# A change to a kernel

A Trainium2 kernel in raw Bass. Each change is traced through the code before it is run; then its result is given, and at the end why.

## The inputs

From the reference program:

~~~python
D_MODEL = 1024
BATCH = 1
SEQ = 512
DEPTH = 2
CTX_LEN = 256
GRID_W = 64
N_EVEN = (DEPTH + 1) // 2
N_ODD = DEPTH // 2
N_ADA = 9
D_FF = 2816
HY_WIDTH = 512
RG_WIDTH = 512
EV_IN = 3 * HY_WIDTH + 2 * RG_WIDTH
EV_MIX = HY_WIDTH + RG_WIDTH
HY_SHORT = 3
HY_EMB = 33
HY_BANDS = (HY_EMB - 1) // 2
HY_FILT_HIDDEN = 64
HY_TARGET = 1e-2
HY_DECAY_PCT_SHORT = 0.3
HY_DECAY_PCT_LONG = 1.5
HY_MAX_DECAY = math.log(HY_TARGET) / HY_DECAY_PCT_SHORT
HY_MIN_DECAY = math.log(HY_TARGET) / HY_DECAY_PCT_LONG
HY_SHIFT = 0.05
RG_CONV = 4
RG_PAD_L = 2
RG_PAD_R = 1
RG_BLOCKS = 8
RG_BLOCK_DIM = RG_WIDTH // RG_BLOCKS
RG_C = 8.0
MLA_HEADS = 16
MLA_Q_LORA = 768
MLA_KV_LORA = 256
MLA_NOPE = 64
MLA_ROPE = 32
MLA_V = 64
MLA_IN = MLA_Q_LORA + MLA_KV_LORA + MLA_ROPE
MLA_SCALE = (MLA_NOPE + MLA_ROPE) ** -0.5
ROPE_AXIS_PAIRS = MLA_ROPE // 4
ROPE_BASE = 10000.0
Q_BLOCK = 128
ALPHA = (2.0 * DEPTH) ** 0.25
BETA = (8.0 * DEPTH) ** -0.25
LN_EPS = 1e-6
RMS_EPS = 1e-6
~~~

The reference program's inputs, by name, type and shape:

~~~text
x: float32 [1, 512, 1024]
c: float32 [1, 1024]
ctx: float32 [1, 256, 1024]
c_ctx: float32 [1024]
ada_w: float32 [2, 1024, 9216]
ada_b: float32 [2, 9216]
ln_g: float32 [2, 3, 1024]
ln_b: float32 [2, 3, 1024]
ffn_w_in: float32 [2, 2, 1024, 5632]
ffn_w_out: float32 [2, 2, 2816, 1024]
ev_w_in: float32 [1, 1024, 2560]
ev_w_out: float32 [1, 1024, 1024]
hy_conv_w: float32 [1, 3, 1536]
hy_conv_b: float32 [1, 1536]
hy_filt_w1: float32 [1, 33, 64]
hy_filt_b1: float32 [1, 64]
hy_filt_w2: float32 [1, 64, 64]
hy_filt_b2: float32 [1, 64]
hy_filt_w3: float32 [1, 64, 1024]
hy_sin_freq: float32 [1, 2, 64]
hy_bias: float32 [1, 512]
rg_conv_w: float32 [1, 4, 512]
rg_conv_b: float32 [1, 512]
rg_a_w: float32 [1, 2, 8, 64, 64]
rg_a_b: float32 [1, 2, 512]
rg_x_w: float32 [1, 2, 8, 64, 64]
rg_x_b: float32 [1, 2, 512]
rg_lambda: float32 [1, 2, 512]
mla_w_in: float32 [1, 1024, 1056]
mla_q_norm: float32 [1, 768]
mla_kv_norm: float32 [1, 256]
mla_w_q_up: float32 [1, 768, 1536]
mla_w_kv_up: float32 [1, 256, 2048]
mla_w_out: float32 [1, 1024, 1024]
~~~

## The kernel

This version passes the check below. Parts that the changes do not touch are left out, as marked.

~~~python
import math
from contextlib import ExitStack
import numpy as np
import concourse.bass as bass
from concourse import mybir
P = 128
D = 1024
KC = D // P
LAT, CTX = 512, 256
TOK = LAT + CTX
SEGS = ((0, LAT), (LAT, CTX))
HALF = TOK // 2
# ... lines 13 to 16 left out
FI = FC // 2
# ... lines 18 to 26 left out
HY = 512
# ... lines 28 to 33 left out
TB = TOK // P
LB, CB_ = LAT // P, CTX // P
# ... lines 36 to 54 left out
    at = 0
# ... lines 56 to 62 left out
def constants():
    out = {}
    feats, win = [], []
    deltas = np.abs(np.linspace(math.log(1e-2) / 1.5, math.log(1e-2) / 0.3, HY))
    for name, L in (("l", LAT), ("c", CTX)):
# ... lines 68 to 75 left out
        feats.append(np.concatenate([t[:, None], np.cos(ang), -np.sin(ang)], -1))
        win.append(np.exp(-t[:, None] * deltas[None, :]) + 0.05)
    out["feats"] = np.concatenate(feats).T
    win = np.concatenate(win).reshape(TB, P, HY)
    winb = win.copy()
    winb[0, 0] = winb[LB, 0] = 0.0
# ... lines 82 to 90 left out
VROWS = vec_rows()
VT = -(-VROWS // P)
def vec_pieces():
    pieces = []
    for name, (at, rows) in VEC.items():
        done = 0
        while done < rows:
            t, r = (at + done) // P, (at + done) % P
            n = min(rows - done, P - r)
            pieces.append((name, done, t, r, n))
            done += n
    return pieces
def build(nc, A, out):
# ... lines 104 to 108 left out
    def sb(name, shape, dt=F32, at=None):
        size = 4 * int(np.prod(shape[1:]))
        if at is None:
            at = free[0]
            free[0] += -(-size // 32) * 32
        assert at + size <= 229344, (name, at + size - 229344)
        return nc.alloc_sbuf_tensor_at(name, list(shape), dt, offset=at)
    X = sb("X", [P, KC, TOK])
    h_at = free[0]
    HHI = sb("HHI", [P, KC, TOK], F32R)
    HLO = sb("HLO", [P, KC, TOK], F32R)
    SQ = sb("SQ", [P, KC, TOK], F32, at=h_at)
    RAW = [sb(f"RAW{s}", [P, 1024]) for s in range(2)]
    w_at = free[0]
    WHI = {s: sb(f"WHI{s}", [P, 2048], F32R) for s in "AB"}
    WLO = {s: sb(f"WLO{s}", [P, 2048], F32R) for s in "AB"}
    r1 = free[0]
# ... lines 126 to 133 left out
    r1_end = free[0]
    VECS = sb("VECS", [P, VT * P])
# ... lines 136 to 142 left out
    ID = sb("ID", [P, P])
# ... lines 144 to 149 left out
    r2 = free[0]
# ... lines 151 to 153 left out
    def region(start, end):
        at = [start]
        def place(name, shape, dt=F32):
            size = -(-4 * int(np.prod(shape[1:])) // 32) * 32
            t = sb(name, shape, dt, at=at[0])
            at[0] += size
            assert at[0] <= end, (name, at[0] - end)
            return t
        return place
    WSH = sb("WSH", [P, 8, 512], F32R, at=w_at)
    WSL = sb("WSL", [P, 8, 512], F32R, at=w_at + 16384)
    P1 = sb("P1", [P, HALF], F32, at=w_at + 7 * 2048)
    U3 = sb("U3", [P, HALF], F32, at=w_at + 16384 + 7 * 2048)
    place = region(r2 + 17408, TOP)
    TH_ = {n: [place(f"TH{n}{k}", [P, 2, HALF], F32R) for k in range(2)] for n in (1, 2)}
    TL_ = {n: [place(f"TL{n}{k}", [P, 2, HALF], F32R) for k in range(2)] for n in (1, 2)}
    TL_[3] = [place("TL30", [P, 2, HALF], F32R)]
    TM_ = {n: [sb(f"TM{n}{k}", [P, 2, HALF], F32, at=r2 + 17408 + 3072 * (4 + 2 * (n - 1) + k)) for k in range(2)]
           for n in (1, 2)}
    TM_[3] = [sb("TM30", [P, 2, HALF], F32, at=r2 + 17408 + 3072 * 8), sb("TM31", [P, 2, HALF], F32, at=r1 + 34816 + 6144)]
    HL32 = sb("HL32", [P, KC, TOK], F32, at=h_at + 24576)
    place = region(r1 + 34816, r1_end)
    TH_[3] = [place(f"TH3{k}", [P, 2, HALF], F32R) for k in range(2)]
    TL_[3].append(place("TL31", [P, 2, HALF], F32R))
    place = region(w_at, r1 + 16384)
    XIN = place("XIN", [P, TB, D])
    VIN = place("VIN", [P, VT, P])
    FEATS = place("FEATS", [HY_EMB, TOK])
    FW1 = place("FW1", [HY_EMB, FH])
    FW2 = place("FW2", [FH, FH])
    FW3 = place("FW3", [FH, 2 * HY])
    KOUT = place("KOUT", [P, 2, 2, HY])
    place = region(h_at, h_at + 49152)
    FILT = place("FILT", [P, TB, 2, HY])
    FWDL = place("FWDL", [P, LB, LB, 2, P])
    FWDC = place("FWDC", [P, CB_, CB_, 2, P])
    place = region(r1 + 16384, r1_end)
    WINT = place("WINT", [P, TB, 2, HY])
    place = region(r2 + 17408, TOP)
    FZ = place("FZ", [FH, TOK])
    FN = place("FN", [FH, TOK])
    FS = place("FS", [FH, TOK])
    HF_ = place("HF_", [P, 2, HY])
    place = region(r1, r1_end)
    PAD = [place(f"PAD{n}", [P, PADW]) for n in range(3)]
    XC = place("XC", [P, HC, GT_])
    GATED = place("GATED", [P, HC, GT_])
    T_ = [place(f"RT{n}", [P, GT_]) for n in range(3)]
    BD = [place("BD0", [P, 2, P])]
    place = region(r2, TOP)
    U = place("U", [P, HC, GT_])
# ... lines 205 to 207 left out
    BD.append(place("BD1", [P, 2, P]))
    place = region(w_at, r1)
    UTL = place("UTL", [P, LB, HY])
    YL = [place("YL0", [P, LB, HY])]
    UTC = place("UTC", [P, CB_, HY])
    YC0 = place("YC0", [P, CB_, HY])
    YC1 = [sb(f"YC1{n}", [P, HY], F32, at=h_at + 24576 * n + 10240) for n in range(CB_)]
    YL.append(place("YL1", [P, LB, HY]))
    ISLAB = [RAW[1]] + [sb(f"ISLAB{n}", [P, 1024], F32, at=r2 + 2 * 12320 + 4096 * n) for n in range(LB)]
    SLAB, KFS, TMP = [], [], []
    for n in range(2):
        place = region(h_at + 24576 * n, h_at + 24576 * n + 12288)
        SLAB.append(place(f"SLAB{n}", [P, 1024]))
        KFS.append(place(f"KFS{n}", [P, 2, HY]))
        TMP.append(place(f"TMP{n}", [P, HY]))
    place = region(r2, TOP)
# ... lines 224 to 227 left out
    WVL = sb("WVL", [P, KVC, MH * VD], F32R, at=r2 + 9216)
# ... lines 229 to 232 left out
    place = region(r1, r1_end)
# ... lines 234 to 237 left out
    WVH = sb("WVH", [P, KVC, MH * VD], F32R, at=w_at)
    PAIRS = MH // 2
    VALL = sb("VALL", [P, PAIRS, 2, TB, 2, VD], F32R, at=h_at)
    OHI = [sb(f"OHI{i}", [P, LAT], F32R, at=h_at + 6144 * i) for i in range(PAIRS)]
    OLO = [sb(f"OLO{i}", [P, LAT], F32R, at=h_at + 6144 * i + 2048) for i in range(PAIRS)]
    WQH, WQL = [], []
    place = region(w_at - 8192, w_at)
    for t, name in ((WQH, "WQH0"), (WQL, "WQL0")):
        t.append(place(name, [P, QC_, P], F32R))
    WKH, WKL = (place(f"WK{n}", [P, KVC, P], F32R) for n in "HL")
    place = region(w_at + 16384, w_at + 24576)
    for t, name in ((WQH, "WQH1"), (WQL, "WQL1")):
        t.append(place(name, [P, QC_, P], F32R))
    QT = [None, place("QT1", [P, LAT])]
    place = region(w_at + 8192, w_at + 16384)
    KH = [place(f"KH{z}", [P, TOK], F32R) for z in range(2)]
    TMPO = [place(f"TMPO{z}", [VD, CTX]) for z in range(2)]
    place = region(w_at + 24576, r1)
    KLO = [place(f"KL{z}", [P, TOK], F32R) for z in range(2)]
    O32 = [place("O320", [P, LAT])] + [sb(f"O32{i}", [P, LAT], F32, at=h_at + 6144 * (i - 1) + 4096) for i in range(1, PAIRS)]
    place = region(r2 + 4096, TOP)
    PTH = [place(f"PTH{z}", [P, TB, 2 * P], F32R) for z in range(2)]
    PTL = [place(f"PTL{z}", [P, TB, 2 * P], F32R) for z in range(2)]
# ... lines 261 to 266 left out
    SQ4 = [sb(f"SQ4{m}", [P, CTX], F32, at=h_at + 6144 * m + 4096) for m in range(KC)]
    OUT = sb("OUT", [P, LAT // P, D], F32, at=h_at)
    KF = nc.dram_tensor("filter_spectra", (LB + CB_, P, 2, HY), F32, kind="Internal").ap()
    PSALL = nc.alloc_psum_tensor("PSALL", [P, 8, 512], F32)
    PS = [PSALL[:, b, :] for b in range(8)]
    vin_in, xin_in = sem("vin_in"), sem("xin_in")
    const_ok = sem("const_ok")
    tr_done, tr_taken = sem("tr_done"), sem("tr_taken")
# ... lines 275 to 287 left out
        sem(f"ln_{n}") for n in ("add", "sum", "var", "mu", "cen", "sq", "std", "rstd", "n", "h32", "x"))
    flt_in, tab_in, kf_out = sem("flt_in"), sem("tab_in"), [sem(f"kf_out{n}") for n in range(2)]
    f_pe, f_sin, f_dve, f_win, f_filt, f_spec = (sem(f"f_{n}") for n in ("pe", "sin", "dve", "win", "filt", "spec"))
# ... lines 291 to 298 left out
    inv_in = [sem(f"inv_in{n}") for n in range(1 + LB)]
# ... lines 300 to 317 left out
    count = dict(q=0, A=0, B=0, W=0, evac=0, g=0, gB=0, gs=0, ln=0, h=0, tr=0, ada=0, taken=0)
    class Counts:
        def __init__(self, q, A, B, W, evac, g, gB, gs, ln, h, tr, ada, taken):
            self.q, self.A, self.B, self.W, self.evac, self.g = q, A, B, W, evac, g
            self.gB, self.gs, self.ln, self.h, self.tr, self.ada, self.taken = gB, gs, ln, h, tr, ada, taken
    plan = {}
    def stage(name, **steps):
        plan[name] = Counts(**count)
# ... lines 326 to 360 left out
    NF = LB + CB_
# ... lines 362 to 406 left out
    def blocks_of(part):
        H = (HHI, HLO)[part]
        T = (TH_, TL_)[part]
# ... lines 410 to 434 left out
    def h_slot(name, a, m):
# ... lines 436 to 440 left out
        first = h + KC * a
# ... lines 442 to 448 left out
        return PS[STAT_BANKS[name][a if name in HALVED else s]][:, 0:n]
    FIN_TILES = [(2 * a + t, half) for a in range(2) for half in range(2) for t in range(2)]
    def squares_at(name, a, m):
        lo, n, _ = part(name, a)
# ... lines 453 to 455 left out
    def _(sp):
# ... lines 457 to 473 left out
        for name, first, t, r, n in vec_pieces():
            sp.dma_start(VIN[r:r + n, t, :], rows[name][first:first + n, :]).then_inc(vin_in, 16)
# ... lines 476 to 479 left out
        for t in range(LAT // P):
            sp.dma_start(XIN[:, t, :], A["x"][0, t * P:(t + 1) * P, :]).then_inc(xin_in, 16)
        for t in range(CTX // P):
            sp.dma_start(XIN[:, LAT // P + t, :], A["ctx"][0, t * P:(t + 1) * P, :]).then_inc(xin_in, 16)
        sp.dma_start(WINT[:, :, :, :], A["win"]).then_inc(tab_in, 16)
        for b in range(LB):
            sp.dma_start(FWDL[:, b, :, :, :], A["fwd_l"][b]).then_inc(tab_in, 16)
        for b in range(CB_):
            sp.dma_start(FWDC[:, b, :, :, :], A["fwd_c"][b]).then_inc(tab_in, 16)
# ... lines 489 to 546 left out
        for n in range(2):
            sp.wait_ge(kf_out[n], 16 * NF // 2)
# ... lines 549 to 588 left out
        for n, at in enumerate(MLA_COLS):
# ... lines 590 to 628 left out
    def _(pool):
        pool.memset(ID[:, :], 0.0).then_inc(const_ok, 1)
# ... lines 631 to 702 left out
        def weights_low(h):
# ... lines 704 to 707 left out
            for src, at, n, to in MAIN[h % 2]:
                parts.append((WRAW[h % 2][:, :, src:src + n], hi[:, :, to:to + n], lo[:, :, to:to + n]))
# ... lines 710 to 784 left out
    def _(act):
        act.wait_ge(tr_taken, VT)
# ... lines 787 to 791 left out
        for n, name in enumerate(("c", "c_ctx")):
            at, rows = VEC[name]
            act.activation(SC[:, :, n], VECS[:, at:at + rows], ACT.Silu).then_inc(cond_ok, 1)
        def ada_take(n):
            act.wait_ge(ada_sum, n + 1)
# ... lines 797 to 806 stand in the diff
                if n >= 2 and v == 0:
                    act.wait_ge(kf_out[n % 2], 16 * (n // 2))
                act.activation(KOUT[:, n % 2, v, :], PS[4 + 2 * (n % 2) + v][:, :], ACT.Copy).then_inc(f_spec, 1)
            act.wait_ge(f_spec, 2 * (n + 1))
            act.dma_start(KF[n], KOUT[:, n % 2, :, :]).then_inc(kf_out[n % 2], 16)
        def h_make(j, name, a, m):
            lo, n, s = part(name, a)
            h32, free = h_slot(name, a, m)
            if free:
                act.wait_ge(h_lo, free)
            act.activation(h32, X[:, m, lo:lo + n], ACT.Identity, bias=CB[:, j, m, s:s + 1],
                           scale=CG[:, j, m, s:s + 1]).then_inc(ln_h32, 1)
            act.wait_ge(ln_h32, plan[name].h + KC * a + m + 1)
            act.activation(HHI[:, m, lo:lo + n], h32, ACT.Copy).then_inc(h_hi, 1)
        def split_hi(slot, half, q, i, wait_pe):
# ... lines 822 to 824 left out
            act.activation(WHI[slot][:, 1024 * half:1024 * half + 1024], RAW[raw_slot(q)][:, :],
                           ACT.Copy).then_inc(hi_done, 1)
        def ffn(name, S, ada, nxt):
# ... lines 828 to 834 left out
            def silus(slot, i):
# ... lines 836 to 838 left out
                for s in range(S):
                    lo, n = SEGS[s]
# ... lines 841 to 843 left out
            def body(i, last=False, ada=False):
# ... lines 845 to 848 left out
                for slot, d, half, j in ffn_halves(last)[2:]:
                    if ada and slot == "W" and half == 0:
                        ada_take(p.ada + i - 1)
# ... lines 852 to 865 left out
            for e, s in enumerate(ORDER[2]):
                lo, n = SEGS[s]
# ... lines 868 to 872 left out
        def wide(name, ada, nxt):
            p = plan[name]
            blk = BLOCKS[name]
            def silu_classic(slot, i):
# ... lines 877 to 879 left out
                for s in range(2):
                    lo, n = SEGS[s]
# ... lines 882 to 884 left out
            def gate_hi(slot, i):
                act.wait_ge(mul[slot], p.gs + 2 * (i + 1))
                act.wait_ge(pe["W"], p.W + 2 * KC * i)
                act.activation(GHI[slot][:, :], GM[slot][:, :], ACT.Copy).then_inc(ghi[slot], 1)
            def first_copy(slot, i):
# ... lines 890 to 892 left out
                act.activation(P1[:, :], PS[0 if slot == "A" else 3][:, 0:HALF], ACT.Copy).then_inc(g_p1, 1)
# ... lines 894 to 901 left out
            def raw_hi(n, q, i, taken):
                act.wait_ge(raw_in[raw_slot(q)], raw_value(q, i))
                act.wait_ge(*taken)
                act.activation(WSH[:, 0:2, :], RAW[raw_slot(q)][:, :].rearrange("p (a n) -> p a n", a=2),
                               ACT.Copy).then_inc(g_hi, 1)
            def mix_hi(n, count, place, raw, cols, taken):
                act.wait_ge(g_mix, 4 * n + count)
                act.wait_ge(*taken)
                return act.activation(WSH[:, place, :], raw[:, 512 * cols:512 * cols + 512], ACT.Copy)
            def second_hi(n, q, i, taken):
                act.wait_ge(raw_in[raw_slot(q + 1)], raw_value(q + 1, i))
                act.wait_ge(*taken)
                act.activation(WSH[:, 6, :], RAW[raw_slot(q + 1)][:, 512:1024], ACT.Copy).then_inc(g_hi, 1)
            def unit(slot, i, rows, q, ada=False):
# ... lines 916 to 918 left out
                first, second = RAW[raw_slot(q)], RAW[raw_slot(q + 1)]
# ... lines 920 to 923 left out
                mix_hi(n, 1, 2, first, 0, (g_pe, 5 * v + 4)).then_inc(g_hi, 1)
                mix_hi(n, 2, 3, second, 0, (g_pe, 5 * v + 5)).then_inc(g_hi, 1)
                second_hi(n, q, i, (pe[slot], used + 1))
                silu_second(slot, i)
                mix_hi(n, 3, 4, second, 1, (g_pe, 5 * v + 2)).then_inc(g_hi, 1)
                if ada:
                    ada_take(p.ada + i - 1)
                mix_hi(n, 4, 5, first, 1, (pe[slot], used + 2)).then_inc(hi_done, 2)
# ... lines 932 to 937 left out
            def t_high(dst, src, count):
                act.wait_ge(t_mix, 28 * blk + count)
                act.activation(dst, src, ACT.Copy).then_inc(t_hi, 1)
# ... lines 941 to 959 left out
            first, second = RAW[raw_slot(q)], RAW[raw_slot(q + 1)]
            raw_hi(n, q, 1, (pe["A"], p.A + 4))
            mix_hi(n, 1, 2, first, 0, (pe["A"], p.A + 4)).then_inc(g_hi, 1)
            mix_hi(n, 2, 3, second, 0, (pe["A"], p.A + 4)).then_inc(g_hi, 1)
            silu_classic("B", 1)
            second_hi(n, q, 1, (pe["B"], p.B + 4))
            mix_hi(n, 3, 4, second, 1, (pe["B"], p.B + 4)).then_inc(g_hi, 1)
            mix_hi(n, 4, 5, first, 1, (pe["B"], p.B + 4)).then_inc(hi_done, 2)
# ... lines 968 to 1006 left out
        def layernorm(name, S, j, nxt):
            p = plan[name]
            def mean(a):
                lo, n, _ = part(name, a)
                act.wait_ge(ln_sum, p.ln + a + 1)
                act.activation(MU[:, lo:lo + n], stat_bank(name, a), ACT.Copy, scale=1.0 / D).then_inc(ln_mu, 1)
            def square(a, m):
                lo, n, _ = part(name, a)
                act.wait_ge(ln_cen, KC * (p.ln + a) + m + 1)
                act.activation(squares_at(name, a, m), X[:, m, lo:lo + n], ACT.Square).then_inc(ln_sq, 1)
# ... lines 1017 to 1032 left out
            def h(a, m):
                act.wait_ge(ln_n, KC * (p.ln + a) + m + 1)
                h_make(j, name, a, m)
# ... lines 1036 to 1061 left out
        def even_mixer():
# ... lines 1063 to 1094 left out
            for u in range(10):
# ... lines 1096 to 1100 left out
                for half in range(2):
                    if u < HC and half == 1:
                        dst.append(None)
                    else:
                        dst.append(pad)
# ... lines 1106 to 1108 left out
                if u == 9:
                    for t in range(TB):
                        act.wait_ge(ut_pe, t + 1)
                        act.activation(ut_tile(t), PS[t % 3][:, :], ACT.Copy).then_inc(ut_ok, 1)
                for s in range(2):
                    for half in range(2):
# ... lines 1115 to 1119 left out
                        else:
# ... lines 1121 to 1123 left out
                            act.activation(PAD[k % 3][:, LAG + lo:LAG + lo + n], src, ACT.Copy).then_inc(mx_taken, 1)
# ... lines 1125 to 1127 left out
                    decays(u - 1)
            act.wait_ge(inv_pe, HC)
            ev_split("ev_out", 0, 3)
            act.wait_ge(inv_pe, 2 * HC)
            ev_split("ev_out", 1, 3)
            ev_split("ev_out", 2, 3)
# ... lines 1134 to 1148 stand in the diff
        wide("ffn0", N_ADA - ADA_FIRST, "ev_in")
        layernorm("ln0", 2, 1, "ev_in")
        even_mixer()
        layernorm("ln1", 2, 2, "ffn1")
        wide("ffn1", N_ADA, "ffn2")
        layernorm("ln2", 2, 3, "ffn2")
        wide("ffn2", 0, "mla_in")
        layernorm("ln3", 2, 4, "mla_in")
        def odd_mixer():
# ... lines 1158 to 1179 left out
            def values(t):
                act.wait_ge(v_pe, t + 1)
                act.activation(VALL[:, 4 * (t % 2):4 * (t % 2) + 4, :, t // 2, 0, :],
                               PS[V_BANKS[t % 4]][:, :].rearrange("p (i z n) -> p i z n", i=4, z=2), ACT.Copy).then_inc(v_th, 1)
            in_split(2)
            act.wait_ge(pe["A"], p.A + 3)
            for s in range(2):
                lo, n = SEGS[s]
                for half in range(2):
                    src = PS[half][:, 0:LAT] if s == 0 else PS[2][:, CTX * half:CTX * half + CTX]
                    act.activation(KV[:, half, lo:lo + n], src, ACT.Copy).then_inc(m_taken, 1)
            in_split(3)
            for e, (T, chunks, lo, n, rs, width) in enumerate(RMS):
                act.wait_ge(m_taken, 2 * e + 2)
                for c in range(chunks):
                    square(KVC * e + c, T[:, c, lo:lo + n], n)
            act.wait_ge(pe["B"], p.B + 2)
            act.activation(KRT[NOPE:QD, LAT:TOK], PS[5][0:ROPE, 0:CTX], ACT.Copy).then_inc(m_taken, 1)
            in_split(4)
            queries_in(2)
            for e, (T, chunks, lo, n, rs, width) in enumerate(RMS):
# ... lines 1201 to 1203 left out
            for to in (0, ROPE, QD):
                act.activation(KRT[to:to + ROPE, :], KRT[NOPE:QD, :], ACT.Copy).then_inc(krp, 1)
            for e, (T, chunks, lo, n, rs, width) in enumerate(RMS):
                for c in range(chunks):
                    act.wait_ge(mr_n, e * KVC + c + 1)
                    act.activation(KVH[:, c, lo:lo + n], T[:, c, lo:lo + n], ACT.Copy).then_inc(mr_hi, 1)
            queries_in(3)
            act.wait_ge(v_in, 16 * KVC)
            act.activation(WVH[:, :, :], VRAW[:, :, :], ACT.Copy).then_inc(v_hi, 1)
            queries_in(4)
            act.wait_ge(krp, 5)
            act.activation(KH[0][NOPE:P, :], KRT[NOPE:P, :], ACT.Copy).then_inc(krp, 1)
            act.activation(KH[1][0:NOPE, :], KRT[0:NOPE, :], ACT.Copy).then_inc(krp, 1)
            def weights_main(h):
# ... lines 1218 to 1220 left out
                for src, _, n, to in MAIN[h % 2]:
                    x = act.activation(WQH[h % 2][:, :, to:to + n], WRAW[h % 2][:, :, src:src + n], ACT.Copy)
                x.then_inc(wq_main, 1)
            def keys_take(i, piece):
                lo, n = SEGS[piece]
# ... lines 1226 to 1228 left out
                act.activation(K32[:, lo:lo + n], PS[7][:, 0:n], ACT.Copy).then_inc(k_ev, 1)
            def keys_high(h):
# ... lines 1231 to 1234 left out
                act.activation(KH[h % 2][rows, :], K32[rows, :], ACT.Copy).then_inc(k_hi, 1)
# ... lines 1236 to 1241 left out
            def turned(g):
# ... lines 1243 to 1245 left out
                act.activation(PTH[(g // 2) % 2][:, :, P * (g % 2):P * (g % 2) + P], TR_, ACT.Copy).then_inc(pt_hi, 1)
            def out_low(e):
# ... lines 1248 to 1250 left out
                act.activation(TMPO[e % 2][:, :], PS[6][VD:P, CTX * (e % 2):CTX * (e % 2) + CTX], ACT.Copy).then_inc(o_tmp, 1)
            def heads_high(i):
                act.wait_ge(o_add, 4 * i + 4)
                act.activation(OHI[i][:, :], O32[i][:, :], ACT.Copy).then_inc(och_hi, 1)
# ... lines 1255 to 1273 left out
            for t in range(7, 2 * TB):
# ... lines 1275 to 1315 left out
        def result(a, m):
# ... lines 1317 to 1319 left out
            act.activation(X[:, m, tok], X[:, m, tok], ACT.Identity, bias=VECS[:, row:row + 1], scale=1.0).then_inc(fin_x, 1)
        def result_out(e):
            t, half = FIN_TILES[e]
            act.wait_ge(fin_tr, e + 1)
            act.activation(OUT[:, t, 512 * half:512 * half + 512], PS[2 + e % 4][:, :], ACT.Copy).then_inc(fin_cp, 1)
# ... lines 1325 to 1335 left out
            result_out(e)
    @block.vector
    def _(dve):
        dve.memset(AG[:, 0, :], ALPHA).then_inc(coef_ok, 1)
        dve.memset(AB[:, 0, :], 0.0).then_inc(coef_ok, 1)
# ... lines 1341 to 1354 stand in the diff
        C3 = TURN - C1 - C2
        MAGIC = 1.5 * 2.0 ** 23
        PI = float(np.nextafter(np.float32(math.pi), np.float32(0)))
        nf = [0]
        def fl(ins):
# ... lines 1360 to 1363 left out
        for n in range(2):
            dve.wait_ge(f_pe, n + 1)
            for s in range(2):
                lo, w = SEGS[s]
# ... lines 1368 to 1374 left out
        def mod_take(n, t, bank=4):
            dve.wait_ge(ada_tr, n + 1)
            at = VEC["ada_b"][0]
            dve.tensor_tensor(
                MOD[:, bass.ds(KC * t, KC), :].rearrange("p (j q) v -> p j q v", q=2),
                PS[bank][:, 0:2 * P].rearrange("p (q j c) -> p j q c", q=2, j=4)[:, :, :, 0:2],
                VECS[:, bass.ds(at + KC * t, KC)].rearrange("p (j q) -> p j q", q=2).unsqueeze(3).broadcast_to([P, 4, 2, 2]),
                ALU.add).then_inc(mod_ok, 1)
# ... lines 1383 to 1387 left out
        def next_unit(name, slot):
            q = plan[name].q + 2 * "AB".index(slot)
            if name == "mla_in" and slot == "B":
                dve.wait_ge(hi_done, q + 1)
                raw = RAW[raw_slot(q)]
                for (src, hi), (_, lo) in zip(KR_PARTS(raw, WHI["B"]), KR_PARTS(raw, WLO["B"])):
                    x = dve.tensor_tensor(lo, src, hi.bitcast(F32), ALU.subtract)
                x.then_inc(lo_done, 1)
# ... lines 1396 to 1406 stand in the diff
            for v in range(2):
                dve.tensor_tensor(HF_[:, v, :], PS[4 + 2 * (t % 2) + v][:, :], WINT[:, t, v, :], ALU.mult).then_inc(f_win, 1)
# ... lines 1409 to 1414 stand in the diff
            ins.then_inc(spl, 1)
            dve.wait_ge(spl, ns[0])
        dve.wait_ge(spl, 2)
        sl(dve.tensor_scalar(SPL[:, 2, :], SPL[:, 1, :], 2.0, None, ALU.add))
        sl(dve.reciprocal(SPL[:, 3, :], SPL[:, 2, :]))
# ... lines 1420 to 1431 left out
        mod_take(2, 2, 2)
# ... lines 1433 to 1469 left out
        def residual(name, S, j):
            for a in range(parts_of(name)):
                lo, n, _ = part(name, a)
                for m in range(KC):
                    dve.wait_ge(ln_h32, plan[name].h + KC * a + m + 1)
                    dve.tensor_scalar(X[:, m, lo:lo + n], X[:, m, lo:lo + n], AG[:, j, m:m + 1],
                                      AB[:, j, m:m + 1], ALU.mult, ALU.add).then_inc(ln_x, 1)
        def center(name, S, a, m):
# ... lines 1478 to 1480 left out
            dve.tensor_tensor(X[:, m, lo:lo + n], X[:, m, lo:lo + n], MU[:, lo:lo + n], ALU.subtract).then_inc(ln_cen, 1)
# ... lines 1482 to 1487 left out
        def norm(name, S, a, m):
            lo, n, _ = part(name, a)
            dve.tensor_tensor(X[:, m, lo:lo + n], X[:, m, lo:lo + n], RSTD[:, lo:lo + n], ALU.mult).then_inc(ln_n, 1)
# ... lines 1491 to 1516 left out
        for a in range(2):
            for m in range(KC):
                low("h0", a, m)
        next_unit("ffn0", "B")
        def ffn(name, S, j, ada, t0, then, nxt, tables=None):
            p = plan[name]
            def gated(slot, i):
                b = 0 if slot == "A" else 3
                for s in range(S):
                    lo, n = SEGS[s]
# ... lines 1527 to 1530 left out
            def parts(slot, i):
                T = TOK if S == 2 else LAT
# ... lines 1533 to 1535 left out
                dve.tensor_copy(GHI[slot][:, 0:T], GM[slot][:, 0:T]).then_inc(ghi[slot], 1)
# ... lines 1537 to 1539 left out
            def accumulate(i, e):
# ... lines 1541 to 1545 left out
                dve.scalar_tensor_tensor(X[:, m, lo:lo + n], down_bank(m, s, S), GATE[:, j, m, s:s + 1],
                                         X[:, m, lo:lo + n], ALU.mult, ALU.add).then_inc(evac, 1)
# ... lines 1548 to 1566 left out
            def last_chunk(s, m):
                lo, n = SEGS[s]
                dve.wait_ge(pe["W"], p.W + KC * S * (FI - 1) + (KC if s == 0 else 0) + m + 1)
                dve.scalar_tensor_tensor(X[:, m, lo:lo + n], last_bank(s, m), GATE[:, j, m, s:s + 1],
                                         X[:, m, lo:lo + n], ALU.mult, ALU.add).then_inc(evac, 1)
            def half_chunk(a, m):
# ... lines 1573 to 1576 left out
                dve.scalar_tensor_tensor(X[:, m, lo:lo + n], down_bank(m, 0, 1)[:, 0:n], GATE[:, j, m, 0:1],
                                         X[:, m, lo:lo + n], ALU.mult, ALU.add).then_inc(evac, 1)
# ... lines 1579 to 1627 left out
        def wide(name, j, ada, t0, then, nxt, tables=None):
# ... lines 1629 to 1648 left out
            def accumulate(i, e):
# ... lines 1650 to 1652 left out
                dve.scalar_tensor_tensor(X[:, m, lo:lo + n], down_bank(m, s, 2), GATE[:, j, m, s:s + 1],
                                         X[:, m, lo:lo + n], ALU.mult, ALU.add).then_inc(evac, 1)
# ... lines 1655 to 1697 left out
            def weights(q, i, n):
                first, second = RAW[raw_slot(q)], RAW[raw_slot(q + 1)]
# ... lines 1700 to 1704 left out
                def difference():
                    dve.wait_ge(raw_in[raw_slot(q + 1)], raw_value(q + 1, i))
                    dve.wait_ge(g_lo, 5 * n + 1)
                    dve.tensor_tensor(first[:, left], first[:, left], second[:, left], ALU.subtract).then_inc(g_mix, 1)
                def total():
                    dve.wait_ge(g_mix, 4 * n + 1)
                    dve.tensor_tensor(second[:, left], second[:, left], second[:, right], ALU.add).then_inc(g_mix, 1)
                def low_difference():
                    dve.wait_ge(g_hi, 5 * n + 2)
                    dve.tensor_tensor(WSL[:, 2, :], first[:, left], WSH[:, 2, :].bitcast(F32), ALU.subtract).then_inc(g_lo, 1)
                def low_total():
                    dve.wait_ge(g_hi, 5 * n + 3)
                    dve.tensor_tensor(WSL[:, 3, :], second[:, left], WSH[:, 3, :].bitcast(F32), ALU.subtract).then_inc(g_lo, 1)
                def low_second():
                    dve.wait_ge(g_hi, 5 * n + 4)
                    dve.tensor_tensor(WSL[:, 6, :], second[:, right], WSH[:, 6, :].bitcast(F32), ALU.subtract).then_inc(g_lo, 1)
                def mix_second():
                    dve.wait_ge(g_lo, 5 * n + 4)
                    dve.wait_ge(g_mix, 4 * n + 2)
                    dve.tensor_tensor(second[:, right], second[:, right], first[:, left], ALU.subtract).then_inc(g_mix, 1)
                def last_mix():
                    dve.wait_ge(g_mix, 4 * n + 3)
                    dve.tensor_tensor(first[:, right], first[:, right], second[:, right], ALU.subtract).then_inc(g_mix, 1)
                def low_third():
                    dve.wait_ge(g_hi, 5 * n + 5)
                    dve.tensor_tensor(WSL[:, 4, :], second[:, right], WSH[:, 4, :].bitcast(F32), ALU.subtract).then_inc(g_lo, 1)
                def low_last():
                    dve.wait_ge(hi_done, q + 2 + 6 * i)
                    dve.tensor_tensor(WSL[:, 5, :], first[:, right], WSH[:, 5, :].bitcast(F32), ALU.subtract).then_inc(lo_done, 2)
# ... lines 1734 to 1809 left out
            def rebuild_mix(k):
                x, t = slice(2 * k, 2 * k + 2), TM_[2][k][:, :, :]
                first = seven(name, "A", FI - 1)
                dve.wait_ge(g_pe, 5 * first + 2)
# ... lines 1814 to 1825 left out
            def last_chunk(s, m):
                lo, n = SEGS[s]
                dve.wait_ge(pe["W"], p.W + 2 * KC * (FI - 1) + (KC if s == 0 else 0) + m + 1)
                dve.scalar_tensor_tensor(X[:, m, lo:lo + n], last_bank(s, m), GATE[:, j, m, s:s + 1],
                                         X[:, m, lo:lo + n], ALU.mult, ALU.add).then_inc(evac, 1)
# ... lines 1831 to 1955 left out
        def even_mixer():
# ... lines 1957 to 1966 left out
            def convolve(k, dst):
# ... lines 1968 to 1970 left out
                first = 0 if kind == "rg" else 1
# ... lines 1972 to 2173 left out
        def odd_mixer():
# ... lines 2175 to 2207 left out
            for e, (T, chunks, lo, n, rs, width) in enumerate(RMS):
                rms_scale(e, rs, lo, n)
                for c in range(chunks):
                    dve.scalar_tensor_tensor(T[:, c, lo:lo + n], T[:, c, lo:lo + n], VECS[:, kvn + c:kvn + c + 1],
                                             rs[:, lo:lo + n], ALU.mult, ALU.mult).then_inc(mr_n, 1)
            for e, (T, chunks, lo, n, rs, width) in enumerate(RMS):
                for c in range(chunks):
                    dve.wait_ge(mr_hi, e * KVC + c + 1)
                    dve.tensor_tensor(KVL_[:, c, lo:lo + n], T[:, c, lo:lo + n], KVH[:, c, lo:lo + n].bitcast(F32),
# ... lines 2217 to 2249 left out
            for t in range(8, 2 * TB):
                values(t)
            for i in range(PAIRS):
                more = i + 1 < PAIRS
                for s in range(8):
# ... lines 2255 to 2259 left out
                    dve.tensor_reduce(st[:, 0:1], SC_(g), mybir.AxisListType.X, ALU.max).then_inc(s_max, 1)
# ... lines 2261 to 2281 left out
        for a in range(2):
            inverse("final", 1, a)
            lo, n, _ = part("final", a)
            for m in range(KC):
                row = VEC["ln_g"][0] + KC * (DEPTH * 3 - 1) + m
                dve.scalar_tensor_tensor(X[:, m, lo:lo + n], X[:, m, lo:lo + n], VECS[:, row:row + 1], RSTD[:, lo:lo + n],
                                         ALU.mult, ALU.mult).then_inc(ln_n, 1)
    @block.tensor
    def _(te):
        te.wait_ge(const_ok, 6)
        te.wait_ge(vin_in, 16 * len(vec_pieces()))
        for t in range(VT):
            if t >= 2:
# ... lines 2295 to 2310 stand in the diff
            for k in ks:
                slot = k % ADA_RING
                te.wait_ge(ada_in[slot], 16 * (2 * n + k // ADA_RING + 1))
                for j in range(4):
                    x = te.matmul(PS[3][32 * j:32 * j + 32, 0:D // 4], SC[:, k, :],
                                  ADA[slot][:, j * D // 4:(j + 1) * D // 4], start=(k == 0), stop=(k == KC - 1))
                    if k == KC - 1 and j == 3:
                        x.then_inc(ada_sum, 1)
                    elif j == 3:
                        x.then_inc(ada_used, 1)
        def ada_columns(n, bank=4):
            te.wait_ge(ada_row, n + 1)
            if not (isinstance(n, int) and n == 0):
                te.wait_ge(mod_ok, n)
            for q in range(2):
                te.transpose(PS[bank][:, q * P:(q + 1) * P], ADAP[:, q * P:(q + 1) * P], ID[:, :])\
                    .then_inc((ada_used, ada_tr)[q], 1)
        def filter_layer(n):
            if n:
                te.wait_ge(f_sin, 1)
            for s in range(2):
                lo, w = SEGS[s]
                x = te.matmul(PS[4 + s][0:FH, 0:w], (FW1, FW2)[n][:, :], (FEATS, FS)[n][:, lo:lo + w], start=True, stop=True)
            x.then_inc(f_pe, 1)
        def filter_rows(t):
            if t >= 2:
                te.wait_ge(f_win, 2 * (t - 1))
            for v in range(2):
                te.matmul(PS[4 + 2 * (t % 2) + v][:, :], FS[:, t * P:(t + 1) * P], FW3[:, v * HY:(v + 1) * HY],
                          start=True, stop=True).then_inc(f_pe, 1)
        def spectra(n):
            k, b = FREQ[n]
            T, blocks, t0 = (FWDL, LB, 0) if k == 0 else (FWDC, CB_, LB)
            if n < 2:
                te.wait_ge(f_win, 2 * TB)
            else:
                te.wait_ge(f_spec, 2 * (n - 1))
            te.wait_ge(f_filt, 2 * TB)
            for v in range(2):
                for t in range(blocks):
                    x = te.matmul(PS[4 + 2 * (n % 2) + v][:, :], T[:, b, t, v, :], FILT[:, t0 + t, v, :],
                                  start=(t == 0), stop=(t == blocks - 1))
                x.then_inc(f_pe, 1)
# ... lines 2354 to 2381 stand in the diff
            for k, (w_hi, w_lo) in enumerate(parts):
                if wait is not None:
                    wait(k)
                te.matmul(out, w_hi, x_hi(k), start=(k == 0), stop=False)
                te.matmul(out, w_hi, x_lo(k), start=False, stop=False)
                x = te.matmul(out, w_lo, x_hi(k), start=False, stop=(k == ks - 1))
            return x
        def sums(name, S, a, evicted, ms=None):
            lo, n, _ = part(name, a)
            count, done = adds(name, a)
            for m in [0] + list(range(count + 1, KC)) if ms is None else ms:
                te.wait_ge(*((ln_add, done + count) if m == 0 else (evac, evicted(m))))
                x = te.matmul(stat_bank(name, a), ONES[:, :], RSTD[:, lo:lo + n] if m == 0 else X[:, m, lo:lo + n],
# ... lines 2395 to 2404 left out
        def first_pair(name, S, ln, lo_at, widths, done):
# ... lines 2406 to 2427 left out
            if parts_of(ln) == 2 and ln != "h0":
# ... lines 2429 to 2431 left out
            for slot in "AB":
                if ln == "h0":
# ... lines 2434 to 2436 left out
        def ffn(name, S, ada, ln, then):
            p = plan[name]
            def up(slot, i, between=None, last=False):
# ... lines 2440 to 2445 left out
                for s in ORDER[S] if last else range(S):
                    if s == 1 and between is not None:
                        between()
                    lo, n = SEGS[s]
# ... lines 2450 to 2462 left out
            def down(i, ada=False):
# ... lines 2464 to 2468 left out
                for e, (m, s) in enumerate(down_groups(S)):
                    if ada and e == 9:
                        ada_products(ada_n[0], range(ADA_RING, KC))
                    if ada and e == 12:
                        ada_columns(ada_n[0])
                    lo, n = SEGS[s]
# ... lines 2475 to 2480 left out
            def last_down():
# ... lines 2482 to 2487 left out
                def chunk(s, m, bank, lo=None):
                    lo, n = SEGS[s] if lo is None else (lo, CTX)
# ... lines 2490 to 2800 left out
        def even_mixer():
            even_in()
            def forward(n):
                k, b = FREQ[n]
                blocks, t0 = (LB, 0) if k == 0 else (CB_, LB)
                te.wait_ge(slab_in[n % 2], 16 * (n // 2 + 1))
                te.wait_ge(ut_ok, TB)
# ... lines 2808 to 2820 left out
            te.wait_ge(df_y, 4 * NF - 4)
# ... lines 2822 to 2828 left out
            te.wait_ge(df_y, 4 * NF)
# ... lines 2830 to 2842 left out
            te.wait_ge(hy_t, 2 * NF + 2 * HC)
# ... lines 2844 to 2848 left out
        def odd_mixer():
# ... lines 2850 to 2963 left out
            for i in range(PAIRS):
                more = i + 1 < PAIRS
                for s in range(8):
                    g = 8 * i + s
                    if g == 1:
                        te.wait_ge(v_tl, 2 * TB)
# ... lines 2970 to 3033 left out
~~~

## The check

Each version is built for the chip and then run in the instruction-level simulator with its race detector on. The run must end, and the outputs must be finite and agree with the reference within bounds. A version can fail by a data race, a semaphore race, a deadlock, NaN or inf, wrong values, a read of memory that it has not written, or a refusal by the build. The simulator fills memory that was never written with NaN and refuses most reads of bytes that still belong to an earlier tile.

## Change 1, to the kernel above

~~~diff
--- before.py
+++ after.py
@@ -797,10 +797,21 @@
             if not (isinstance(n, int) and n == 0):
                 act.wait_ge(ada_tr, n)
             act.activation(ADAP[:, :], PS[3][:, 0:D // 4], ACT.Copy).then_inc(ada_row, 1)
-        for n in range(2):
+        def filter_sine(n):
             act.wait_ge(f_dve, 8 * (n + 1))
             act.activation(FS[:, :], FZ[:, :], ACT.Sin).then_inc(f_sin, 1)
-            ada_take(n)
+        def x_take(m):
+            tr = plan["x"].tr
+            act.wait_ge(tr_done, tr + 2 * m + 1)
+            act.activation(X[:, m, 0:LAT], PS[2 * (m % 2)][:, 0:LAT], ACT.Copy).then_inc(tr_taken, 1)
+            act.wait_ge(tr_done, tr + 2 * m + 2)
+            act.activation(X[:, m, LAT:TOK], PS[2 * (m % 2) + 1][:, 0:CTX], ACT.Copy).then_inc(tr_taken, 1)
+        filter_sine(0)
+        for m in range(KC):
+            x_take(m)
+        filter_sine(1)
+        ada_take(0)
+        ada_take(1)
         def spectra_take(n):
             for v in range(2):
                 act.wait_ge(f_pe, 2 + 2 * TB + 2 * n + v + 1)
@@ -1134,15 +1145,22 @@
             act.wait_ge(y_rg, 2 * HC)
             for half in range(2):
                 split_hi("W", half, po.q + 6 + half, 0, po.W)
+        spectra_take(0)
+        spectra_take(1)
         ada_take(2)
         act.wait_ge(tr_taken, plan["ada_first"].tr)
         next_unit("ffn0", "A")
-        for n in range(NF):
-            spectra_take(n)
+        spectra_take(2)
+        spectra_take(3)
         act.wait_ge(coef_ok, COEF_FIRST)
-        for a in range(2):
-            for m in range(KC):
-                h_make(0, "h0", a, m)
+        for m in range(3):
+            h_make(0, "h0", 0, m)
+        spectra_take(4)
+        for m in range(3, KC):
+            h_make(0, "h0", 0, m)
+        spectra_take(5)
+        for m in range(KC):
+            h_make(0, "h0", 1, m)
         for n in range(2):
             act.wait_ge(kf_out[n], 16 * NF // 2)
         next_unit("ffn0", "B")
@@ -1341,14 +1359,6 @@
         for t in range(VT):
             dve.wait_ge(tr_done, t + 1)
             dve.tensor_copy(VECS[:, t * P:(t + 1) * P], PS[t % 2][:, 0:P]).then_inc(tr_taken, 1)
-        def x_take(m):
-            tr = plan["x"].tr
-            dve.wait_ge(tr_done, tr + 2 * m + 1)
-            dve.tensor_copy(X[:, m, 0:LAT], PS[2 * (m % 2)][:, 0:LAT]).then_inc(tr_taken, 1)
-            dve.wait_ge(tr_done, tr + 2 * m + 2)
-            dve.tensor_copy(X[:, m, LAT:TOK], PS[2 * (m % 2) + 1][:, 0:CTX]).then_inc(tr_taken, 1)
-        for m in range(KC):
-            x_take(m)
         TURN = 2 * math.pi
         C1 = 6.28125
         C2 = float(np.array(np.array(TURN - C1, np.float32).view(np.uint32) & np.uint32(0xFFFFF000), np.uint32).view(np.float32))
@@ -1396,11 +1406,10 @@
                 return
             for half in range(2):
                 split_lo(slot, half, q + half, 0)
-        mod_take(0, 0, 2)
         dve.wait_ge(tab_in, 16 * 7)
         for t in range(TB):
             if t == 4:
-                mod_take(1, 1, 2)
+                mod_take(0, 0, 2)
             dve.wait_ge(f_pe, 2 + 2 * (t + 1))
             if t:
                 dve.wait_ge(f_filt, 2 * t)
@@ -1409,6 +1418,7 @@
             dve.wait_ge(f_win, 2 * (t + 1))
             dve.tensor_tensor(FILT[:, t, 0, :], HF_[:, 1, :], HF_[:, 0, :], ALU.add).then_inc(f_filt, 1)
             dve.tensor_tensor(FILT[:, t, 1, :], HF_[:, 1, :], HF_[:, 0, :], ALU.subtract).then_inc(f_filt, 1)
+        mod_take(1, 1, 2)
         ns = [2]
         def sl(ins):
             ns[0] += 1
@@ -2295,16 +2305,6 @@
                 te.wait_ge(tr_taken, t - 1)
             r = min(P, VROWS - t * P)
             te.transpose(PS[t % 2][:, 0:r], VIN[0:r, t, :], ID[0:r, 0:r]).then_inc(tr_done, 1)
-        te.wait_ge(xin_in, 16 * TOK // P)
-        for m in range(KC):
-            for s in range(2):
-                lo, n = SEGS[s]
-                e = plan["x"].tr + 2 * m + s
-                te.wait_ge(tr_taken, e - 3 if m >= 2 else VT)
-                for t in range(n // P):
-                    x = te.transpose(PS[2 * (m % 2) + s][:, t * P:(t + 1) * P],
-                                     XIN[:, lo // P + t, m * P:(m + 1) * P], ID[:, :])
-                x.then_inc(tr_done, 1)
         def ada_products(n, ks=range(KC)):
             if ks[0] == 0 and not (isinstance(n, int) and n == 0):
                 te.wait_ge(ada_row, n)
@@ -2354,28 +2354,40 @@
         first, second = range(ADA_RING), range(ADA_RING, KC)
         te.wait_ge(flt_in, 16 * 8)
         filter_layer(0)
+        filter_layer(1)
+        te.wait_ge(xin_in, 16 * TOK // P)
+        for m in range(KC):
+            for s in range(2):
+                lo, n = SEGS[s]
+                e = plan["x"].tr + 2 * m + s
+                te.wait_ge(tr_taken, e - 3 if m >= 2 else VT)
+                for t in range(n // P):
+                    x = te.transpose(PS[2 * (m % 2) + s][:, t * P:(t + 1) * P],
+                                     XIN[:, lo // P + t, m * P:(m + 1) * P], ID[:, :])
+                x.then_inc(tr_done, 1)
         te.wait_ge(cond_ok, 2)
         te.wait_ge(tr_taken, plan["ada_first"].tr)
         ada_products(0, first)
-        ada_products(0, second)
-        filter_layer(1)
-        ada_columns(0, 2)
-        ada_products(1, first)
         te.wait_ge(f_sin, 2)
         filter_rows(0)
         filter_rows(1)
-        ada_products(1, second)
+        ada_products(0, second)
         filter_rows(2)
         filter_rows(3)
+        ada_columns(0, 2)
+        ada_products(1, first)
+        filter_rows(4)
+        filter_rows(5)
+        ada_products(1, second)
+        te.wait_ge(tab_in, 16 * 7)
+        spectra(0)
         ada_columns(1, 2)
         ada_products(2, first)
-        filter_rows(4)
-        filter_rows(5)
+        spectra(1)
         ada_products(2, second)
-        te.wait_ge(tab_in, 16 * 7)
-        spectra(0)
+        spectra(2)
         ada_columns(2, 2)
-        for n in range(1, NF):
+        for n in range(3, NF):
             spectra(n)
         def product(out, parts, k_of, x_hi, x_lo, wait=None):
             ks = len(parts)
~~~

### Trace

1. Hunks in diff order.
 - ACT start: the loop of sine and `ada_take` becomes `filter_sine(0)`, eight `x_take(m)` (new on ACT: reads PS[0..3], writes X, waits `tr_done`, increments `tr_taken`), `filter_sine(1)`, `ada_take(0)`, `ada_take(1)`.
 - ACT later: `spectra_take(0..5)` is spread around `ada_take(2)`, `next_unit("ffn0", "A")` and the `h_make(0, "h0", ...)` calls, which write HHI and an h32 slot.
 - DVE: `x_take` is removed.
 - DVE: `mod_take(0, 0, 2)` moves to t == 4 and `mod_take(1, 1, 2)` moves after the filter loop.
 - PE: the X transposes leave the place after the VIN transposes.
 - PE: the transposes return after `filter_layer(1)`; the `ada_*`, `filter_rows` and `spectra` calls are interleaved anew.

2. Is ACT legal for `x_take`? It reads fp32 PSUM and writes fp32 SBUF, which the engine may do. In the load, X keeps one writer per element. The first reader, `h_make`, follows ACT's `wait_ge(tr_taken, plan["ada_first"].tr)`, so the same-engine read after write has a completed wait.

3. Do two engines incrementing `tr_taken` race? DVE makes the first VT increments. ACT begins with `wait_ge(tr_taken, VT)`, so its increments come after all of them. For m = 0 and 1 the PE waits for VT; for m = 2, s = 0 it waits for e-3 = tr+1, the take of PS[0]; for m = 7, s = 1 it waits for tr+12, which includes the m = 5 take of PS[3]. Only ACT increments in that phase. Closed.

4. Can the filter start hang? PE layer 0 gives `f_pe` 1, DVE gives `f_dve` 8, and ACT sine 0 gives `f_sin` 1. PE `filter_layer(1)` waits for exactly that and precedes the transposes. ACT then waits on `tr_done`, which PE supplies after layer 1. Sine 1 waits for `f_dve` 16, which implies `f_pe` 2, so FS has been read before it is overwritten. DVE starts layer 1's FZ chain after `f_pe` 2, and that is behind `f_sin` 1. No cycle.

5. PS[2] and PS[3] pass from X to ada: `te.wait_ge(tr_taken, plan["ada_first"].tr)` precedes `ada_products(0, first)`. PS[4] and PS[5] pass from layer 1 to `filter_rows(0)` behind `f_sin` 2. Both close.

6. Ada chain. Rows 2 and 3 need `f_win` 2 and 4. `ada_columns(0, 2)` needs `ada_row` 1, which ACT makes after `ada_sum` 1. Rows 4 and 5 need `f_win` 6 and 8, reached by t = 2 and 3, before DVE's `mod_take(0)` at t = 4. `spectra(0)` needs 12 in both `f_win` and `f_filt`. `ada_columns(1, 2)` needs `ada_row` 2 and `mod_ok` 1, both available. `ada_take(2)` sits behind `spectra_take(1)`; PE issues `spectra(1)` and the products of n = 2 without needing `ada_row` 3. `spectra(2)` needs `f_spec` 2 from take 0. `ada_columns(2, 2)` needs `ada_row` 3 and `mod_ok` 2, with `mod_take(1)` right after the DVE loop. The sequence of products and columns is unchanged, so the `ada_used` numbers keep their meaning. No deadlock shows in the printed lines.

7. Semaphore numbers for spectra: PE still makes 2 layer counts, 12 row counts and 2 per spectrum. `spectra_take(n)` waits for 14+2n+v+1. Take 5 therefore ends at 26, the last count. The PSUM pairs alternate 4,5 and 6,7; `spectra(5)` waits for `f_spec` 8, which is take 3. KOUT keeps its own wait on `kf_out`. Closed.

8. Does weight unit A overwrite live bytes? WHI A and WLO A lie over XIN (`w_at` to `w_at+24576`). All transposes have finished by the `tr_taken` wait. KOUT lies beyond XIN, VIN and the FW tiles; XIN through FW3 already pass 24576. Closed for A; unit B still waits for `kf_out`.

9. What do the early `h_make` calls overwrite? `HHI` is at `h_at`, KC*TOK*4 = 24576 bytes. `place = region(h_at, h_at + 49152)` puts `FILT` [P, 6, 2, 512] at the same `h_at`, 6*4096 = 24576 bytes: exactly HHI's bytes. FWDL follows at 24576..40960 and FWDC at 40960..45056, under HLO. The old code ran all six `spectra_take` before any `h_make`, so the `f_pe` waits proved that every matmul reading FILT had finished. That protection is now partial.

10. Who still reads FILT? `spectra(n)` reads `FILT[:, t0 + t, v, :]`. The definition of FREQ is left out. If the four latent blocks come first, spectra 4 and 5 read rows 4 and 5, bytes 16384..24576. `h_make` with m = 0..2 touches bytes below 9216, which only spectra 0..3 read: harmless under that order. After take 4, m = 3..7 run. HHI row m starts at 3072*m: m = 6 starts at 18432 and m = 7 at 21504, both inside the bytes of rows 4 and 5 that `spectra(5)` reads. Take 5 comes only after m = 7.

11. Could FREQ's order save this? Any order leaves `spectra(5)` reading either rows 0..3 (bytes 0..16384) or rows 4..5. The a = 0 writes of m = 0..7 hit both ranges before take 5. If context came first, even m = 0 conflicts.

12. Does another wait order `spectra(5)` before those writes? `coef_ok` rests on `mod_take(2)` and `ada_columns(2, 2)`, which PE issues after `spectra(2)`, before 3..5. `spectra_take(4)` proves `f_pe` only up to `spectra(4)`. `h_make` waits on `h_lo` for a slot and on its own `ln_h32`; DVE's low part follows `h_hi`. Parts of `h_slot` and `low` are left out, but nothing printed ties them to the last `f_pe`. In the other direction, `spectra(5)` waits for `f_spec` 8, `f_filt` 12 and nothing about HHI. Neither side is ordered.

13. Further exposure: DVE's low parts write HLO over FWDL, with m = 4 at 36864..39936 from `h_at`, while FWDL block 3 is 36864..40960. The same missing wait leaves this FWDL pair open.

14. Weighing: the moved takes, the bank handovers and the ada chain are ordered. The fault is ACT writing HHI over FILT while PE may still read it for `spectra(5)`. No printed wait separates the two on any schedule, so the race detector should report it before a wrong spectrum shows in the output. The forecast is a data race in SBUF.

Verdict before the run: it fails with a data race (chance of passing: 8 in 100).

### Result

The version read memory that it had not written, or went out of bounds.

~~~text
RuntimeError: Attempt to read data for sbuf tensor FILT_119 (id: 76) accessed memory that's potentially conflicting with
  - HHI_50 (line 115, 
~~~

## Trying a fix

Step 9 found this fault and step 12 the missing order. The cut message names `FILT_119` (id 76) as read and `HHI_50`, line 115, as the conflict. `spectra_take(4)` and `spectra_take(5)` must precede every `h_make`; a partial move would rest on left-out `FREQ`.

~~~diff
--- before.py
+++ after.py
@@ -1153,13 +1153,10 @@
         spectra_take(2)
         spectra_take(3)
+        spectra_take(4)
+        spectra_take(5)
         act.wait_ge(coef_ok, COEF_FIRST)
-        for m in range(3):
-            h_make(0, "h0", 0, m)
-        spectra_take(4)
-        for m in range(3, KC):
-            h_make(0, "h0", 0, m)
-        spectra_take(5)
-        for m in range(KC):
-            h_make(0, "h0", 1, m)
+        for a in range(2):
+            for m in range(KC):
+                h_make(0, "h0", a, m)
         for n in range(2):
             act.wait_ge(kf_out[n], 16 * NF // 2)
~~~

Take 5 waits for `f_pe` 26, after the last matmul that reads FILT, FWDL or FWDC, so every write of HHI, and through `h_hi` of HLO, follows it. PE needs only `f_spec` 8 for `spectra(5)`, which take 3 supplies, and `ada_take(2)` still comes first, so no cycle appears. The early takes, bank handovers and weight unit A stay as changed. The remaining risk is a second fault in left-out lines, which looks small. Chance of passing: 88 in 100.

The patched version passed the check.

The run confirms that the patched version passes; it was not run on a chip. The patch cures the fault but gives up the interleaving of takes 4 and 5 with `h_make`. "Must precede every `h_make`" is too strong: in step 10's order, the rows of HHI and HLO for m = 0..4 overlap only bytes that spectra 0..3 read, so those calls may come before takes 4 and 5. That rests on `FREQ` and on the h32 slots of `h_slot`, both left out. Moving FILT, FWDL and FWDC to free bytes, if there are enough, would be another repair. "PE needs only `f_spec` 8" leaves out `f_filt` 12. That HLO follows through `h_hi` rests on left-out lines.

## Why change 1 failed

The deciding rule is the check's own: most reads of bytes that another tensor now holds are refused. Before the change, ACT ran all six `spectra_take(n)` before any `h_make`, so their `f_pe` waits put every FILT matmul before the first HHI write. By the code a chip is exposed too, since nothing printed orders the write with the read and the PE could multiply h values as filter taps (not run).

The trace in hindsight. Steps 9 to 12 reached the cause; step 14 chose the wrong label: "the race detector should report it before a wrong spectrum shows". It assumed, without checking, that the detector speaks first. The stated check also refuses most reads of bytes that belong to another tile, and `FILT` and `HHI` are two tensors on one address range. The aliasing in step 9 was the sign to weigh a refused read above a data race.

Step 10 is true but incomplete. It names m = 6 and 7 as inside FILT rows 4 and 5; row m = 5 of HHI covers 15360..18432 and FILT row 4 starts at 16384, so that row overlaps as well.

Step 13's second exposure, HLO over FWDL, has the right arithmetic. In the patched version FWDL and FWDC stay there, and take 5 ahead of every `h_make` puts their last reads before the h0 work on ACT. The counts in steps 3 and 7 hold.

To carry over. When a change moves writes of one tensor ahead of waits that guarded an aliased tensor, compare the byte ranges with the last reads still outstanding. If the two names differ, expect this simulator possibly to report the stale-owner read instead of a race.
